# Attention loop over 64 query tiles: score look-ahead raised from two to three, with tile-pool buffer counts rebalanced

A Trainium2 kernel in Tile, reviewed for correctness before it was run.

## The reference

~~~python
import math
import jax
import jax.numpy as jnp
from jax import lax
import numpy as np
D_MODEL = 1024
BATCH = 1
SEQ = 512
DEPTH = 2
GRID_W = 64
CTX_LEN = 256
N_MIXERS = 3
FFN_HIDDEN = -(-8 * D_MODEL // (3 * 256)) * 256
CONV_WIDTH = 3
MLA_HEADS = D_MODEL // 64
MLA_Q_LORA = 3 * D_MODEL // 4
MLA_KV_LORA = D_MODEL // 4
MLA_NOPE = 64
MLA_ROPE = 32
MLA_V = 64
DIFF_HEADS = 8
DIFF_HEAD_DIM = D_MODEL // (2 * DIFF_HEADS)
ROPE_THETA = 10000.0
NORM_EPS = 1e-6
Q_BLOCK = 128
kernel_name = 'hybrid_conv_mla_diffattn_dit_trunk'
def rms_norm(x, g):
    xf = x.astype(jnp.float32)
    y = xf * lax.rsqrt(jnp.mean(xf * xf, axis=-1, keepdims=True) + NORM_EPS)
    return (y * g.astype(jnp.float32)).astype(x.dtype)
def modulate(h, shift, scale):
    return h * (1.0 + scale) + shift
def swiglu(h, w_gate, w_up, w_down):
    return (jax.nn.silu(h @ w_gate) * (h @ w_up)) @ w_down
def axial_rope_tables(rows, rot_dim):
    axis_dim = rot_dim // 2
    inv_freq = ROPE_THETA ** (-jnp.arange(0, axis_dim, 2, dtype=jnp.float32) / axis_dim)
    row = jnp.repeat(jnp.arange(rows, dtype=jnp.float32), GRID_W)
    col = jnp.tile(jnp.arange(GRID_W, dtype=jnp.float32), rows)
    ang_r = row[:, None] * inv_freq
    ang_c = col[:, None] * inv_freq
    ang = jnp.concatenate([ang_r, ang_r, ang_c, ang_c], axis=-1)
    return jnp.cos(ang), jnp.sin(ang)
def apply_axial_rope(x, cos, sin):
    a = x.shape[-1] // 2
    h = a // 2
    xr, xc = x[..., :a], x[..., a:]
    rot = jnp.concatenate([-xr[..., h:], xr[..., :h], -xc[..., h:], xc[..., :h]], axis=-1)
    return x * cos.astype(x.dtype) + rot * sin.astype(x.dtype)
def sweep_query_blocks(block_fn, *qs):
    b, n = qs[0].shape[:2]
    if n % Q_BLOCK or n == Q_BLOCK:
        return block_fn(*qs)
    nb = n // Q_BLOCK
    blocks = tuple(jnp.swapaxes(a.reshape(b, nb, Q_BLOCK, *a.shape[2:]), 0, 1) for a in qs)
    out = lax.map(lambda blk: block_fn(*blk), blocks)
    out = jnp.swapaxes(out, 0, 1)
    return out.reshape(b, n, *out.shape[3:])
def short_conv_mixer(h, w_in, conv_k, conv_b, w_out):
    b_gate, c_gate, u = jnp.split(h @ w_in, 3, axis=-1)
    z = c_gate * u
    pad = CONV_WIDTH // 2
    y = lax.conv_general_dilated(z, conv_k[:, None, :], window_strides=(1,), padding=((pad, pad),),
                                 dimension_numbers=('NWC', 'WIO', 'NWC'), feature_group_count=D_MODEL)
    y = y + conv_b
    return (b_gate * y) @ w_out
def _mla_project(h, cos, sin, with_q, w_in, q_norm_g, w_q_up, kv_norm_g, w_kv_up,
                 qn_nope_g, qn_rope_g, kn_nope_g, kn_rope_g):
    b, n, _ = h.shape
    proj = h @ (w_in if with_q else w_in[:, MLA_Q_LORA:])
    if with_q:
        q_lat, proj = proj[..., :MLA_Q_LORA], proj[..., MLA_Q_LORA:]
    kv_lat, k_pe = proj[..., :MLA_KV_LORA], proj[..., MLA_KV_LORA:]
    kv = (rms_norm(kv_lat, kv_norm_g) @ w_kv_up).reshape(b, n, MLA_HEADS, MLA_NOPE + MLA_V)
    k_nope = rms_norm(kv[..., :MLA_NOPE], kn_nope_g)
    v = kv[..., MLA_NOPE:]
    k_pe = rms_norm(k_pe, kn_rope_g)
    if cos is not None:
        k_pe = apply_axial_rope(k_pe, cos, sin)
    if not with_q:
        return None, None, k_nope, k_pe, v
    q = (rms_norm(q_lat, q_norm_g) @ w_q_up).reshape(b, n, MLA_HEADS, MLA_NOPE + MLA_ROPE)
    q_nope = rms_norm(q[..., :MLA_NOPE], qn_nope_g)
    q_pe = rms_norm(q[..., MLA_NOPE:], qn_rope_g)
    if cos is not None:
        q_pe = apply_axial_rope(q_pe, cos[:, None, :], sin[:, None, :])
    return q_nope, q_pe, k_nope, k_pe, v
def _mla_block(k_nope, k_pe, v):
    scale = (MLA_NOPE + MLA_ROPE) ** -0.5
    def attend(q_nope, q_pe):
        s = (jnp.einsum('bqhd,bkhd->bhqk', q_nope, k_nope)
             + jnp.einsum('bqhr,bkr->bhqk', q_pe, k_pe))
        p = jax.nn.softmax(s.astype(jnp.float32) * scale, axis=-1).astype(v.dtype)
        return jnp.einsum('bhqk,bkhd->bqhd', p, v)
    return attend
def mla_mixer(a_ctx, a_lat, ctx_out, cos, sin, w_in, q_norm_g, w_q_up, kv_norm_g, w_kv_up,
              qn_nope_g, qn_rope_g, kn_nope_g, kn_rope_g, w_out):
    prm = (w_in, q_norm_g, w_q_up, kv_norm_g, w_kv_up, qn_nope_g, qn_rope_g, kn_nope_g, kn_rope_g)
    cq_n, cq_p, ck_n, ck_p, cv = _mla_project(a_ctx, None, None, ctx_out, *prm)
    lq_n, lq_p, lk_n, lk_p, lv = _mla_project(a_lat, cos, sin, True, *prm)
    b, n = a_lat.shape[:2]
    attend_lat = _mla_block(jnp.concatenate([ck_n, lk_n], axis=1),
                            jnp.concatenate([ck_p, lk_p], axis=1),
                            jnp.concatenate([cv, lv], axis=1))
    o_lat = sweep_query_blocks(attend_lat, lq_n, lq_p).reshape(b, n, MLA_HEADS * MLA_V) @ w_out
    o_ctx = None
    if ctx_out:
        o_ctx = sweep_query_blocks(_mla_block(ck_n, ck_p, cv), cq_n, cq_p)
        o_ctx = o_ctx.reshape(b, a_ctx.shape[1], MLA_HEADS * MLA_V) @ w_out
    return o_ctx, o_lat
def _diff_project(h, cos, sin, with_q, w_in, qn_g, kn_g):
    b, n, _ = h.shape
    proj = h @ (w_in if with_q else w_in[:, D_MODEL:])
    parts = jnp.split(proj, 3 if with_q else 2, axis=-1)
    k = rms_norm(parts[-2].reshape(b, n, DIFF_HEADS, 2, DIFF_HEAD_DIM), kn_g)
    v = parts[-1].reshape(b, n, DIFF_HEADS, 2 * DIFF_HEAD_DIM)
    if cos is not None:
        k = apply_axial_rope(k, cos[:, None, None, :], sin[:, None, None, :])
    if not with_q:
        return None, k, v
    q = rms_norm(parts[0].reshape(b, n, DIFF_HEADS, 2, DIFF_HEAD_DIM), qn_g)
    if cos is not None:
        q = apply_axial_rope(q, cos[:, None, None, :], sin[:, None, None, :])
    return q, k, v
def _diff_block(k, v, lam):
    scale = DIFF_HEAD_DIM ** -0.5
    k1, k2 = k[..., 0, :], k[..., 1, :]
    def attend(q):
        s1 = jnp.einsum('bqhd,bkhd->bhqk', q[..., 0, :], k1).astype(jnp.float32) * scale
        s2 = jnp.einsum('bqhd,bkhd->bhqk', q[..., 1, :], k2).astype(jnp.float32) * scale
        p = jax.nn.softmax(s1, axis=-1) - lam * jax.nn.softmax(s2, axis=-1)
        return jnp.einsum('bhqk,bkhe->bqhe', p.astype(v.dtype), v)
    return attend
def diff_mixer(a_ctx, a_lat, ctx_out, cos, sin, lam_init, w_in, qn_g, kn_g,
               lq1, lk1, lq2, lk2, sub_g, w_out):
    lam = (jnp.exp(jnp.sum(lq1.astype(jnp.float32) * lk1.astype(jnp.float32)))
           - jnp.exp(jnp.sum(lq2.astype(jnp.float32) * lk2.astype(jnp.float32))) + lam_init)
    cq, ck, cv = _diff_project(a_ctx, None, None, ctx_out, w_in, qn_g, kn_g)
    lq, lk, lv = _diff_project(a_lat, cos, sin, True, w_in, qn_g, kn_g)
    def finish(o):
        o = rms_norm(o, sub_g) * (1.0 - lam_init)
        return o.reshape(o.shape[0], o.shape[1], D_MODEL) @ w_out
    attend_lat = _diff_block(jnp.concatenate([ck, lk], axis=1), jnp.concatenate([cv, lv], axis=1), lam)
    o_lat = finish(sweep_query_blocks(attend_lat, lq))
    o_ctx = finish(sweep_query_blocks(_diff_block(ck, cv, lam), cq)) if ctx_out else None
    return o_ctx, o_lat
def setup_inputs(seed: int = 0) -> dict:
    key = jax.random.key(seed)
    ks = iter(jax.random.split(key, 40))
    def nrm(shape, scale):
        return jax.random.normal(next(ks), shape, jnp.float32) * scale
    def gain(shape):
        return 1.0 + 0.02 * jax.random.normal(next(ks), shape, jnp.float32)
    n_a, n_b, n_c = (len(range(k, DEPTH, N_MIXERS)) for k in range(N_MIXERS))
    d, f = D_MODEL, FFN_HIDDEN
    return {
        'x': nrm((BATCH, SEQ, d), 1.0),
        'c': nrm((BATCH, d), 1.0),
        'ctx': nrm((BATCH, CTX_LEN, d), 1.0),
        'c_ctx': nrm((d,), 1.0),
        'norm_mix_g': gain((DEPTH, d)),
        'norm_ffn_g': gain((DEPTH, d)),
        'mod_w': nrm((DEPTH, d, 6 * d), 0.5 * d ** -0.5),
        'mod_b': nrm((DEPTH, 6 * d), 0.02),
        'ffn_w_gate': nrm((DEPTH, d, f), d ** -0.5),
        'ffn_w_up': nrm((DEPTH, d, f), d ** -0.5),
        'ffn_w_down': nrm((DEPTH, f, d), f ** -0.5),
        'conv_w_in': nrm((n_a, d, 3 * d), d ** -0.5),
        'conv_k': nrm((n_a, CONV_WIDTH, d), CONV_WIDTH ** -0.5),
        'conv_b': nrm((n_a, d), 0.02),
        'conv_w_out': nrm((n_a, d, d), d ** -0.5),
        'mla_w_in': nrm((n_b, d, MLA_Q_LORA + MLA_KV_LORA + MLA_ROPE), d ** -0.5),
        'mla_q_norm_g': gain((n_b, MLA_Q_LORA)),
        'mla_w_q_up': nrm((n_b, MLA_Q_LORA, MLA_HEADS * (MLA_NOPE + MLA_ROPE)), MLA_Q_LORA ** -0.5),
        'mla_kv_norm_g': gain((n_b, MLA_KV_LORA)),
        'mla_w_kv_up': nrm((n_b, MLA_KV_LORA, MLA_HEADS * (MLA_NOPE + MLA_V)), MLA_KV_LORA ** -0.5),
        'mla_qn_nope_g': gain((n_b, MLA_NOPE)),
        'mla_qn_rope_g': gain((n_b, MLA_ROPE)),
        'mla_kn_nope_g': gain((n_b, MLA_NOPE)),
        'mla_kn_rope_g': gain((n_b, MLA_ROPE)),
        'mla_w_out': nrm((n_b, MLA_HEADS * MLA_V, d), (MLA_HEADS * MLA_V) ** -0.5),
        'diff_w_in': nrm((n_c, d, 3 * d), d ** -0.5),
        'diff_qn_g': gain((n_c, DIFF_HEAD_DIM)),
        'diff_kn_g': gain((n_c, DIFF_HEAD_DIM)),
        'diff_lq1': nrm((n_c, DIFF_HEAD_DIM), 0.1),
        'diff_lk1': nrm((n_c, DIFF_HEAD_DIM), 0.1),
        'diff_lq2': nrm((n_c, DIFF_HEAD_DIM), 0.1),
        'diff_lk2': nrm((n_c, DIFF_HEAD_DIM), 0.1),
        'diff_sub_g': gain((n_c, 2 * DIFF_HEAD_DIM)),
        'diff_w_out': nrm((n_c, d, d), d ** -0.5),
    }
def reference(x, c, ctx, c_ctx, norm_mix_g, norm_ffn_g, mod_w, mod_b, ffn_w_gate, ffn_w_up, ffn_w_down,
              conv_w_in, conv_k, conv_b, conv_w_out,
              mla_w_in, mla_q_norm_g, mla_w_q_up, mla_kv_norm_g, mla_w_kv_up,
              mla_qn_nope_g, mla_qn_rope_g, mla_kn_nope_g, mla_kn_rope_g, mla_w_out,
              diff_w_in, diff_qn_g, diff_kn_g, diff_lq1, diff_lk1, diff_lq2, diff_lk2, diff_sub_g, diff_w_out):
    n_lat = x.shape[1]
    rows = n_lat // GRID_W
    cos_mla, sin_mla = axial_rope_tables(rows, MLA_ROPE)
    cos_diff, sin_diff = axial_rope_tables(rows, DIFF_HEAD_DIM)
    silu_c = jax.nn.silu(c)
    silu_cctx = jax.nn.silu(c_ctx)
    h_lat, h_ctx = x, ctx
    for i in range(DEPTH):
        kind, slot = i % N_MIXERS, i // N_MIXERS
        last = i == DEPTH - 1
        sh1, sc1, g1, sh2, sc2, g2 = jnp.split((silu_c @ mod_w[i] + mod_b[i])[:, None, :], 6, axis=-1)
        a_lat = modulate(rms_norm(h_lat, norm_mix_g[i]), sh1, sc1)
        need_ctx_in = not (last and kind == 0)
        if need_ctx_in:
            csh1, csc1, cg1, csh2, csc2, cg2 = jnp.split(silu_cctx @ mod_w[i] + mod_b[i], 6, axis=-1)
            a_ctx = modulate(rms_norm(h_ctx, norm_mix_g[i]), csh1, csc1)
        if kind == 0:
            o_lat = short_conv_mixer(a_lat, conv_w_in[slot], conv_k[slot], conv_b[slot], conv_w_out[slot])
            o_ctx = None if last else short_conv_mixer(a_ctx, conv_w_in[slot], conv_k[slot], conv_b[slot],
                                                       conv_w_out[slot])
        elif kind == 1:
            o_ctx, o_lat = mla_mixer(a_ctx, a_lat, not last, cos_mla, sin_mla,
                                     mla_w_in[slot], mla_q_norm_g[slot], mla_w_q_up[slot],
                                     mla_kv_norm_g[slot], mla_w_kv_up[slot],
                                     mla_qn_nope_g[slot], mla_qn_rope_g[slot],
                                     mla_kn_nope_g[slot], mla_kn_rope_g[slot], mla_w_out[slot])
        else:
            lam_init = 0.8 - 0.6 * math.exp(-0.3 * i)
            o_ctx, o_lat = diff_mixer(a_ctx, a_lat, not last, cos_diff, sin_diff, lam_init,
                                      diff_w_in[slot], diff_qn_g[slot], diff_kn_g[slot],
                                      diff_lq1[slot], diff_lk1[slot], diff_lq2[slot], diff_lk2[slot],
                                      diff_sub_g[slot], diff_w_out[slot])
        h_lat = h_lat + g1 * o_lat
        h_lat = h_lat + g2 * swiglu(modulate(rms_norm(h_lat, norm_ffn_g[i]), sh2, sc2),
                                    ffn_w_gate[i], ffn_w_up[i], ffn_w_down[i])
        if not last:
            h_ctx = h_ctx + cg1 * o_ctx
            h_ctx = h_ctx + cg2 * swiglu(modulate(rms_norm(h_ctx, norm_ffn_g[i]), csh2, csc2),
                                         ffn_w_gate[i], ffn_w_up[i], ffn_w_down[i])
    return h_lat
_drawn_inputs = setup_inputs
def setup_inputs(seed=0):
    import zlib
    import numpy as np
    out = dict(_drawn_inputs(seed))
    spreads = {}
    factors = {'ctx': 6.031,
     'norm_mix_g': 4.44,
     'norm_ffn_g': 22.414,
     'conv_b': 40.728,
     'mla_q_norm_g': 42.394,
     'mla_kv_norm_g': 47.364,
     'mla_qn_nope_g': 48.391,
     'mla_qn_rope_g': 64.0,
     'mla_kn_nope_g': 60.196,
     'mla_kn_rope_g': 64.0}
    for name, (base, spread) in spreads.items():
        noise = np.random.default_rng([zlib.crc32(name.encode()), seed]).standard_normal(out[name].shape)
        drawn = base * np.exp(spread * noise) if base else spread * noise
        out[name] = jnp.asarray(drawn.astype(out[name].dtype))
    for name, factor in factors.items():
        out[name] = (out[name] * factor).astype(out[name].dtype)
    return out
~~~

## The kernel before

This version passed the check below.

Parts that the change does not touch are left out, as marked.

~~~python
import math
from contextlib import ExitStack
import numpy as np
import concourse.bass as bass
import concourse.tile as tile
from concourse import mybir
from concourse.masks import make_identity
from concourse._compat import with_exitstack
F32 = mybir.dt.float32
F32R = mybir.dt.float32r
I32 = mybir.dt.int32
AF = mybir.ActivationFunctionType
ALU = mybir.AluOpType
AX = mybir.AxisListType
PSUM = bass.MemoryType.PSUM
P = 128
D = 1024
ND = D // P
TL, TC = 512, 256
T = TL + TC
LAT, CTX = slice(0, TL), slice(TL, T)
HA, HB = slice(0, TL // 2), slice(TL // 2, TL)
STREAMS = (CTX, LAT)
FF = 2816
NJ = FF // P
QL, KVL = 768, 256
NH, DN, DR, DV = 16, 64, 32, 64
DH = DN + DR
NT = T // P
NTL = TL // P
EPS = 1e-6
UMAX = 1024
URGENT = 200
GROUPS = [(0, 2), (2, 6), (6, 10), (10, 14), (14, 18), (18, 22)]
V_NMIX, V_NFFN, V_MODB, V_CK, V_CB, V_QG, V_KVG, V_CT = 0, 16, 32, 128, 152, 160, 166, 168
V_QN, V_KN = 184, 185
V_ALL = 186
R_QN, R_QR, R_KN, R_KR, R_C, R_CC = 0, 64, 96, 160, 192, 1216
R_ALL = 2240
# ... lines 40 to 42 left out
def tile_trunk(ctx, tc, hT, cols, rows, rope, mod0, modw, cin, cout, gu, dn0, dn1, dnt, kvin, qin,
# ... lines 44 to 46 left out
    base = ctx.enter_context(tc.tile_pool(name="base", bufs=1))
    stH = ExitStack()
    hid = stH.enter_context(tc.tile_pool(name="hid", bufs=1))
    ones = base.tile([P, 1], F32, name="ones")
    nc.gpsimd.memset(ones, 1.0 / D)
    ident = base.tile([P, P], F32, name="ident")
    make_identity(nc, ident)
    col = base.tile([P, V_ALL], F32, name="col")
    nc.sync.dma_start(out=col, in_=cols)
    h = base.tile([P, ND, TL], F32, name="h")
    M = base.tile([P, 2, 2, 6, ND], F32, name="M")
    G = base.tile([P, 2, 2, 2, ND], F32, name="G")
    rowb = base.tile([P, R_C], F32, name="rowb")
    nc.gpsimd.dma_start(out=rowb, in_=rows[0:R_C].partition_broadcast(P))
    rtab = base.tile([P, 2, 2, NTL, DR], F32, name="rtab")
    gq = base.tile([P, 1], F32, name="gq")
    nc.gpsimd.dma_start(out=rtab[:, 0], in_=rope)
    nc.gpsimd.tensor_scalar(out=gq, in0=col[:, V_QN:V_QN + 1], scalar1=DH ** -0.5, scalar2=None, op0=ALU.mult)
    nc.gpsimd.tensor_tensor(out=gq, in0=gq, in1=col[:, V_KN:V_KN + 1], op=ALU.mult)
    for i, off in ((1, R_KR), (0, R_QR)):
        g = rowb[:, off:off + DR]
        nc.gpsimd.tensor_tensor(out=rtab[:, i, 0], in0=rtab[:, 0, 0],
                                in1=g.unsqueeze(1).to_broadcast([P, NTL, DR]), op=ALU.mult)
        for b in range(2):
            nc.gpsimd.tensor_tensor(
                out=rtab[:, i, 1].rearrange("p t (a b e) -> p t a b e", a=2, b=2)[:, :, :, b],
                in0=rtab[:, 0, 1].rearrange("p t (a b e) -> p t a b e", a=2, b=2)[:, :, :, b],
                in1=g.rearrange("p (a b e) -> p a b e", a=2, b=2)[:, :, 1 - b].unsqueeze(1)
                .to_broadcast([P, NTL, 2, DR // 4]), op=ALU.mult)
    def vcol(off, n):
        return col[:, off:off + n]
    def modb(layer):
        return col[:, V_MODB + 48 * layer:V_MODB + 48 * layer + 48].rearrange("p (s j) -> p s j", s=6)
    nhalf = base.tile([P, 24], F32, name="nhalf")
# ... lines 81 to 94 left out
    def table(func, x):
        d = base.tile([P, 1], F32, tag="dummy", name="dummy")
# ... lines 97 to 103 left out
    class Stream:
# ... lines 105 to 114 left out
        def pump(self):
            while self.issued < len(self.loads) and sum(self.left[i] > 0 for i in self.tiles) < self.nraw:
                ap, n = self.loads[self.issued]
                r = self.raw.tile([P, UMAX], F32, tag="wr", name="wr")
# ... lines 119 to 130 left out
        def split(self, eng=None):
# ... lines 132 to 136 left out
            w = dest() if dest else self.hl.tile([P, 2, 512], F32R, tag="wh", name="wh")
# ... lines 138 to 207 left out
    class Norm:
# ... lines 209 to 213 left out
        def scratch(self, tag):
            return self.tmp.tile([P, 3 * P], F32, tag="c", name=tag, bufs=4)
        def sq(self, j, st):
            n = width(st)
            if j == 0:
                nc.scalar.activation(out=self.acc[:, st], in_=self.hof(j, st), func=AF.Square)
            else:
                t = self.scratch("sq")
                nc.scalar.activation(out=t[:, :n], in_=self.hof(j, st), func=AF.Square)
                (nc.gpsimd if self.l == 0 and self.s == 0 and st is CTX else nc.vector).tensor_tensor(out=self.acc[:, st], in0=self.acc[:, st], in1=t[:, :n], op=ALU.add)
        def ms(self, st):
            n = width(st) // P
            ms = self.ps.tile([P, TL], F32, tag="ps", name="ms")
# ... lines 227 to 229 left out
            x = self.tmp.tile([P, 3, 4], F32, tag="rs", name="rs")
# ... lines 231 to 233 left out
        def rb(self, st, keep=None):
            n = width(st)
            rb = self.ps.tile([P, TL], F32, tag="ps", name="rb")
# ... lines 237 to 266 left out
    def first_units(W, n, ah, al, pspool, norm, early, whole=None):
        ws = [W.get() for _ in range(n)]
        full = [pspool.tile([P, TL], F32, tag="ps", name="pu") for _ in range(n)]
        res = [{LAT.start: p} for p in full]
        for e, st in enumerate(early):
            for i in range(n):
                if st is CTX:
                    res[i][CTX.start] = pspool.tile([P, TL], F32, tag="ps", name="pu")
# ... lines 275 to 285 left out
    def unit(W, ah, al, pspool, streams):
        w = W.get()
        res = {}
        for st in streams:
            res[st.start] = pspool.tile([P, TL], F32, tag="ps", name="pu")
            unit_mm(res[st.start], w, ah, al, st)
        return res
    class Down:
        def __init__(self, W, groups, pspool, streams, upd):
            self.W, self.groups, self.ps, self.streams, self.upd = W, groups, pspool, streams, upd
        def args(self, gi):
            K = self.groups[gi][1] - self.groups[gi][0]
            mper = 8 // K
            return K, mper, mper * P
        def mtile(self, w, m, st, chunks, K, mper, cols):
            ps = self.ps.tile([P, TL], F32, tag="ps", name="pd")
# ... lines 302 to 313 left out
        def k_outer(self, gi, ws, chunks, st, ms, late=1):
            K, mper, cols = self.args(gi)
            n = width(st)
            part = [self.ps.tile([P, TL], F32, tag="ps", name="pk")[:, :n] for _ in ms]
# ... lines 318 to 327 left out
        def last_two(self, gi, chunks, norm, ah, al, late=1):
# ... lines 329 to 331 left out
            for m in range(4):
                norm.sq(m, CTX)
            for m in range(4, 8):
                self.mtile(ws[m // mper], m, CTX, chunks, K, mper, cols)
                norm.sq(m, CTX)
            for prev, st in ((CTX, HA), (HA, HB)):
                for m in range(8):
                    self.mtile(ws[m // mper], m, st, chunks, K, mper, cols)
                    norm.sq(m, st)
                    if m == 1:
                        norm.ms(prev)
# ... lines 343 to 361 left out
    HX, HY = slice(0, T // 2), slice(T // 2, T)
    def fast_pair(W, X, pspool, cnew, sg, h1, h2, split, mid, hook=lambda step: None, halved=False):
        n = width(h1)
        def bank():
            return [pspool.tile([P, TL], F32, tag="ps", name="pf")[:, :n] for _ in range(2)]
# ... lines 367 to 388 left out
        A = bank()
# ... lines 390 to 434 left out
    MID = (4, 6, 10, 14, 18, NJ)
# ... lines 436 to 452 left out
    psA = stPA.enter_context(tc.tile_pool(name="psA", bufs=8, space=PSUM))
    stE = ExitStack()
    early = stE.enter_context(tc.tile_pool(name="early", bufs=1, side="right"))
    wraw = stA.enter_context(tc.tile_pool(name="wrawA", bufs=5))
    whl = stA.enter_context(tc.tile_pool(name="whlA", bufs=6))
    tmp = stA.enter_context(tc.tile_pool(name="tmpA", bufs=2))
    one = stA.enter_context(tc.tile_pool(name="oneA", bufs=1))
    late = {}
    W = Stream(wraw, whl, 5, 5)
    def hc_new():
        return hid.tile([P, 2, T], F32R, tag="hc", name="hc", bufs=6)
    def wt_late():
        return early.tile([P, 2, UMAX], F32R, tag="t1", name="wlast")
# ... lines 466 to 473 left out
    ffn_loads(W, 0, dn0, lambda: late["op"].tile([P, 2, UMAX], F32R, tag="o", name="wlast"))
# ... lines 475 to 478 left out
    t1c = early.tile([P, 3072], F32, tag="t1", name="t1c")
    t2c = early.tile([P, 3072], F32, tag="t2", name="t2c")
    t4c = early.tile([P, 3072], F32, tag="t4", name="t4c")
# ... lines 482 to 491 left out
    hctx = one.tile([P, ND, TC], F32, tag="hctx", name="hctx")
    def hof(j, st):
        return hctx[:, j, :] if st is CTX else h[:, j, st]
    cs = one.tile([P, ND, 2], F32, name="cs")
# ... lines 496 to 498 left out
    sqs = one.tile([P, ND, T], F32, tag="a1", name="sqs")
    turn = {"sq": 0, "u": 0}
    def scratch0(tag):
        turn[tag] += 1
        return sqs[:, turn[tag] % 8] if tag == "sq" else u0[turn[tag] % 2]
    norm = Norm(0, 0, hof, acc, tmp, psA, scratch0)
    for i in range(4):
        nc.sync.dma_start(out=hctx[:, 2 * i:2 * i + 2], in_=hT[:, 2 * i:2 * i + 2, CTX])
        nc.sync.dma_start(out=h[:, 2 * i:2 * i + 2], in_=hT[:, 2 * i:2 * i + 2, LAT])
        for j in (2 * i, 2 * i + 1):
            for st in STREAMS:
                norm.sq(j, st)
    mws = {}
    def mod0_load(q):
        for c in range(4):
            if q % 2 and c > 1:
                mw = modr[c - 2].rearrange("p (k g n) -> p k g n", k=2, g=4)
            else:
                mw = hid.tile([P, 2, 4, P], F32, tag="hc", name="mw", bufs=6)
# ... lines 518 to 520 left out
    def mod0_mm(q, cs_):
        if 0 in cs_:
            psm[q] = psA.tile([P, TL], F32, tag="ps", name="psm")
# ... lines 524 to 528 left out
    def mod0_apply(q):
        nc.vector.tensor_copy(out=mrow, in_=psm[q][:, :P])
        psmt = psA.tile([P, TL], F32, tag="ps", name="psmt")
# ... lines 532 to 540 left out
    ah = one.tile([P, ND, T], F32R, tag="a0", name="ah")
    al = one.tile([P, ND, T], F32R, tag="a1", name="al")
# ... lines 543 to 548 left out
    pw = psA.tile([P, TL], F32, tag="ps", name="warm")
# ... lines 550 to 562 left out
    pu = [{st.start: psA.tile([P, TL], F32, tag="ps", name="pu") for st in STREAMS} for _ in range(3)]
# ... lines 564 to 589 left out
    cb = early.tile([P, 2, D], F32, name="cb")
# ... lines 591 to 596 left out
    def mod_step(n, pool_=False):
        for _ in range(n):
# ... lines 599 to 601 left out
            if pool_:
                r = hid.tile([P, T * 2], F32, tag="hc", name="mr", bufs=6)[:, :D]
                jk = hid.tile([P, T * 2], F32, tag="hc", name="mj", bufs=6)[:, :D] if ns == 2 else r
# ... lines 605 to 662 left out
    ah = one.tile([P, ND, T], F32R, tag="a0", name="ah")
    al = one.tile([P, ND, T], F32R, tag="a1", name="al")
# ... lines 665 to 670 left out
    def sg_new():
        return hid.tile([P, 2, T], F32, tag="hc", name="sg", bufs=6)
# ... lines 673 to 679 left out
    tt = {i: early.tile([P, 2, 4, T // 2], F32R, tag=f"t{i}", name=f"t{i}") for i in (1, 2, 4)}
    def c_new():
        return tmp.tile([P, 3 * P], F32, tag="c", name="c", bufs=4)
# ... lines 683 to 686 left out
    for k in range(4):
# ... lines 688 to 693 left out
        nc.vector.tensor_tensor(out=b11, in0=b11, in1=b12, op=ALU.subtract)
        combo(b11, tt[1][:, 0, k], tt[1][:, 1, k])
        nc.vector.scalar_tensor_tensor(out=b22, in0=b11, scalar=-1.0, in1=b22, op0=ALU.mult, op1=ALU.subtract)
        combo(b22, tt[2][:, 0, k], tt[2][:, 1, k])
        nc.vector.scalar_tensor_tensor(out=b21, in0=b22, scalar=-1.0, in1=b21, op0=ALU.mult, op1=ALU.subtract)
        combo(b21, tt[4][:, 0, k], tt[4][:, 1, k])
    units.append(unit(W, ah, al, psA, STREAMS))
    sg = sg_new()
# ... lines 702 to 710 left out
    X = {"b11": (ah[:, K1, HX], al[:, K1, HX]), "b21": (ah[:, K2, HX], al[:, K2, HX]),
         "b22": (ah[:, K2, HY], al[:, K2, HY]), "t3": (ah[:, K1, HY], al[:, K1, HY]),
         **{f"t{i}": (tt[i][:, 0], tt[i][:, 1]) for i in (1, 2, 4)}}
    gi = 0
    for j in range(2, NJ, 2):
# ... lines 716 to 724 left out
    op = ctx.enter_context(tc.tile_pool(name="op", bufs=1, side="right"))
    stW = ExitStack()
    wkv = stW.enter_context(tc.tile_pool(name="wkv", bufs=1, side="right", reuse_waits="tile"))
    stK = ExitStack()
    kwp = stK.enter_context(tc.tile_pool(name="kwp", bufs=1, side="right", reuse_waits="tile"))
    late["op"] = op
    late["kw"] = lambda u: (kwp.tile([P, 2, 576], F32R, tag="kw", name="kw", bufs=2) if u < 2 else
                            hc_new().rearrange("p a b -> p (a b)")[:, :1152].rearrange("p (a n) -> p a n", a=2))
    acc = kwp.tile([P, T], F32, name="acc1")
    norm = Norm(1, 0, hof, acc, tmp, psA)
    ah = one.tile([P, ND, T], F32R, tag="a0", name="ah")
    al = one.tile([P, ND, T], F32R, tag="a1", name="al")
    down.last_two(5, [chunks.pop(k) for k in range(*GROUPS[5])], norm, ah, al, 2)
    o = op.tile([P, ND, TL], F32, tag="o", name="o")
# ... lines 739 to 750 left out
    NKV = KVL + DR
    kvraw = one.tile([P, NT, NKV], F32, tag="hctx", name="kvraw")
    kst = op.tile([P, 3, NT, 2], F32, name="kst")
# ... lines 754 to 756 left out
    def kv_evac(t):
        nc.scalar.copy(out=kvraw[:, t], in_=kps[t][:, :NKV])
        sqt = tmp.tile([P, 3 * P], F32, tag="c", name="sqt", bufs=4)
        nc.scalar.activation(out=sqt[:, :KVL], in_=kps[t][:, :KVL], func=AF.Square, scale=KVL ** -0.5,
                             accum_out=kst[:, 0, t, 0:1])
        nc.scalar.activation(out=sqt[:, KVL:NKV], in_=kps[t][:, KVL:NKV], func=AF.Square, scale=DR ** -0.5,
                             accum_out=kst[:, 0, t, 1:2])
    def kv_proj(ts_):
        for t in ts_:
            kps[t] = psA.tile([P, TL], F32, tag="ps", name="kps")
# ... lines 767 to 781 left out
    kpe = op.tile([P, NT, DR], F32, name="kpe")
    def halves(x):
        return x.rearrange("p t (a b e) -> p t a b e", a=2, b=2)
    def kv_norm(ts_):
# ... lines 786 to 795 left out
        if n == 2:
            nc.gpsimd.tensor_tensor(out=kpe[:, sl], in0=pe,
                                    in1=rowb[:, R_KR:R_KR + DR].unsqueeze(1).to_broadcast([P, n, DR]), op=ALU.mult)
        else:
            tt = tmp.tile([P, 3 * P], F32, tag="c", name="u", bufs=4)[:, :NTL * DR].rearrange("p (t d) -> p t d", d=DR)
            for b in range(2):
                nc.gpsimd.tensor_tensor(out=halves(tt)[:, :, :, b], in0=halves(pe)[:, :, :, 1 - b],
                                        in1=halves(rtab[:, 1, 1])[:, :, :, b], op=ALU.mult)
            nc.gpsimd.tensor_tensor(out=kpe[:, sl], in0=pe, in1=rtab[:, 1, 0], op=ALU.mult)
            nc.gpsimd.tensor_tensor(out=kpe[:, sl], in0=kpe[:, sl], in1=tt, op=ALU.add)
        for c in range(2):
            pt = psA.tile([P, TL], F32, tag="ps", name="pt")
# ... lines 808 to 815 left out
    qst = op.tile([P, 3, 4, 4], F32, name="qst")
    for blk in range(3):
        qw = [W.get() for _ in range(2)]
        for t in range(4):
            ps = psA.tile([P, TL], F32, tag="ps", name="qps")
# ... lines 821 to 824 left out
            sqt = tmp.tile([P, 3 * P], F32, tag="c", name="sqt", bufs=4)
# ... lines 826 to 838 left out
    qns = [hid.tile([P, 2, T], F32R, tag="hc", name="hc", bufs=6).rearrange("p a b -> p (a b)")
# ... lines 840 to 842 left out
    def q_norm():
        for c in range(6):
            pt = psA.tile([P, TL], F32, tag="ps", name="pt")
            for t in range(4):
                nc.tensor.transpose(pt[:, tok(t)], qraw[t][:, c * P:(c + 1) * P], ident)
            g = vcol(V_QG, 6)[:, c:c + 1]
            nc.scalar.activation(out=qn_h[c], in_=pt, func=AF.Identity, scale=g)
            nc.vector.scalar_tensor_tensor(out=qn_l[c], in0=pt, scalar=g, in1=qn_h[c].bitcast(F32),
                                           op0=ALU.mult, op1=ALU.subtract)
    stK.close()
    stA.close()
    stB = ExitStack()
    def pool(st, name, bufs=1, **kw):
        return st.enter_context(tc.tile_pool(name=name, bufs=bufs, reuse_waits="tile", **kw))
    wrawB = pool(stB, "wrawB", 1)
    whlB = pool(stB, "whlB", 1)
    bE = pool(stB, "bE", 1)
    bL = pool(stB, "bL", 2)
    bgq = []
    def bg(n):
        for _ in range(min(n, len(bgq))):
            bgq.pop(0)[1]()
    def flush(tag):
        while any(t == tag for t, _ in bgq):
            bg(1)
    def defer(tag, f, *args, **kw):
        bgq.append((tag, lambda: f(*args, **kw)))
    wdma, wsplit = {}, {}
    boot = [True]
    def side():
        return nc.vector if boot[0] else nc.gpsimd
    def rsqrt_s(x):
        if boot[0]:
            rsqrt_v(x[:, 1], x[:, 0], x[:, 2])
        else:
            rsqrt(x[:, 1], x[:, 0])
    def w_dma(key, ap, n, bufs):
        r = (wkv if n == 512 else wrawB).tile([P, n], F32, tag=f"r{n}", name="wrb", bufs=bufs)
        nc.sync.dma_start(out=r, in_=ap)
        wdma[key] = r
    def w_split(key, n, bufs):
        r = wdma.pop(key)
        w = (wkv if n == 512 else whlB).tile([P, 2, n], F32R, tag=f"w{n}", name="whb", bufs=bufs)
        nc.scalar.copy(out=w[:, 0], in_=r)
        nc.vector.tensor_tensor(out=w[:, 1], in0=r, in1=w[:, 0].bitcast(F32), op=ALU.subtract)
        wsplit[key] = w
    def kv_load(p):
        return [lambda: w_dma(("kv", p), kvup[p], 512, 1), lambda: w_split(("kv", p), 512, 2)]
    def q_load(g, u):
        return [lambda: w_dma(("q", g, u), qup[3 * g + u], 768, 2), lambda: w_split(("q", g, u), 768, 3)]
    for f in kv_load(0) + q_load(0, 0) + q_load(0, 1) + q_load(0, 2) + kv_load(1):
        f()
    kcats = [bE.tile([P, NT, 2, DN], F32, name=f"kcat{i}") for i in range(2)]
    khs = [bL.tile([P, 2, T], F32R, name=f"kh{i}", bufs=1) for i in range(2)]
    vt = {}
    qcat = {}
    kq = {}
    def bcast(x, shape):
        return x.unsqueeze(len(shape) - 1).to_broadcast(shape)
    def kv_pieces(p):
        w = {}
        def piece(t):
            if t == 0:
                w[0] = wsplit.pop(("kv", p))
                vt[p] = bL.tile([P, NT, 2, P], F32R, tag="v", name="v", bufs=3)
                w[1] = bE.tile([P, NT, 2, DN], F32, tag="ksq", name="ksq")
            ps = getp()
            for e in range(2):
                out_ = ps[:, 256 * e:256 * e + 256]
                tt = tok(t + e)
                for c in range(2):
                    wh, wl = wtile(w[0], 256, c, slice(0, 256))
                    nc.tensor.matmul(out_, kvn[c][:, 0, tt], wh, start=c == 0, stop=False)
                    nc.tensor.matmul(out_, kvn[c][:, 1, tt], wh, start=False, stop=False)
                    nc.tensor.matmul(out_, kvn[c][:, 0, tt], wl, start=False, stop=c == 1)
            v4 = ps.rearrange("p (t e s d) -> p t e s d", t=2, e=2, s=2)
            vv = vt[p][:, t:t + 2]
            nc.scalar.copy(out=vv[:, :, :, :DV], in_=v4[:, :, :, 1])
            nc.scalar.activation(out=w[1][:, t:t + 2], in_=v4[:, :, :, 0], func=AF.Square, scale=DN ** -0.5)
            nc.scalar.copy(out=kcats[p % 2][:, t:t + 2], in_=v4[:, :, :, 0])
            nc.vector.tensor_tensor(out=vv[:, :, :, DV:], in0=v4[:, :, :, 1], in1=vv[:, :, :, :DV].bitcast(F32),
                                    op=ALU.subtract)
        def fin():
            tag = ("kv", p)
            x = bE.tile([P, 3, NT, 2], F32, tag="kx", name="kx", bufs=2)
            kc = kcats[p % 2]
            defer(tag, nc.vector.tensor_reduce, out=x[:, 0], in_=w[1], axis=AX.X, op=ALU.add)
            defer(tag, side().tensor_scalar, out=x[:, 0], in0=x[:, 0], scalar1=EPS, scalar2=1.0, op0=ALU.add,
                  op1=ALU.mult)
            defer(tag, rsqrt_s, x)
            defer(tag, side().tensor_tensor, out=kc, in0=kc, in1=bcast(x[:, 1], [P, NT, 2, DN]), op=ALU.mult)
        return [lambda t=t: piece(t) for t in range(0, NT, 2)] + [fin]
    def q_pieces(g):
        w = {}
        def piece(t, u):
            if t == 0 and u == 0:
                qcat[g] = bE.tile([P, NTL, 4, DH], F32, tag="qcat", name="qcat", bufs=2)
                w[1] = bE.tile([P, 3, 2, NTL, 4], F32, tag="qx", name="qx", bufs=2)
            if u == 0:
                w["ps"] = getp()[:, :384]
            out_ = w["ps"]
            for c in (2 * u, 2 * u + 1):
                wh, wl = wtile(wsplit["q", g, u], 384, c % 2, slice(0, 384))
                nc.tensor.matmul(out_, qn_h[c][:, tok(t)], wh, start=c == 0, stop=False)
                nc.tensor.matmul(out_, qn_l[c][:, tok(t)], wh, start=False, stop=False)
                nc.tensor.matmul(out_, qn_h[c][:, tok(t)], wl, start=False, stop=c == 5)
            if u < 2:
                return
            v4 = out_.rearrange("p (e d) -> p e d", e=4)
            sq = bE.tile([P, 4, DH], F32, tag="qsq", name="qsq", bufs=2)
            nc.scalar.activation(out=sq[:, :, :DN], in_=v4[:, :, :DN], func=AF.Square, scale=DN ** -0.5)
            nc.scalar.activation(out=sq[:, :, DN:], in_=v4[:, :, DN:], func=AF.Square, scale=DR ** -0.5)
            nc.scalar.copy(out=qcat[g][:, t], in_=v4)
            defer(("q", g), nc.vector.tensor_reduce, out=w[1][:, 0, 0, t], in_=sq[:, :, :DN], axis=AX.X, op=ALU.add)
            defer(("q", g), nc.vector.tensor_reduce, out=w[1][:, 0, 1, t], in_=sq[:, :, DN:], axis=AX.X, op=ALU.add)
        def fin(t0):
            x = w[1][:, :, :, t0:t0 + 2]
            defer(("q", g), side().tensor_scalar, out=x[:, 0], in0=x[:, 0], scalar1=EPS, scalar2=1.0,
                  op0=ALU.add, op1=ALU.mult)
            defer(("q", g), rsqrt_s, x)
            for t in (t0, t0 + 1):
                scale(t)
        def scale(t):
            y = w[1][:, 1, :, t]
            qn = qcat[g][:, t, :, :DN]
            qp = qcat[g][:, t, :, DN:]
            for e in range(4):
                defer(("q", g), side().tensor_scalar, out=qn[:, e], in0=qn[:, e], scalar1=y[:, 0, e:e + 1],
                      scalar2=1.0, op0=ALU.mult, op1=ALU.mult)
            def rot():
                nc.gpsimd.tensor_tensor(out=qp, in0=qp, in1=bcast(y[:, 1], [P, 4, DR]), op=ALU.mult)
                tt = bE.tile([P, 4, DR], F32, tag="rt", name="rt", bufs=2)
                for b in range(2):
                    nc.gpsimd.tensor_tensor(
                        out=halves(tt)[:, :, :, b], in0=halves(qp)[:, :, :, 1 - b],
                        in1=rtab[:, 0, 1, t].rearrange("p (a b e) -> p a b e", a=2, b=2)[:, :, b].unsqueeze(1)
                        .to_broadcast([P, 4, 2, 8]), op=ALU.mult)
                nc.gpsimd.tensor_tensor(out=qp, in0=qp,
                                        in1=rtab[:, 0, 0, t].unsqueeze(1).to_broadcast([P, 4, DR]), op=ALU.mult)
                nc.gpsimd.tensor_tensor(out=qp, in0=qp, in1=tt, op=ALU.add)
            defer(("q", g), rot)
        return [[lambda t=t, u=u: piece(t, u) for u in range(3)] for t in range(NTL)], \
            [lambda: fin(0), lambda: fin(2)]
    def k_evac(pt, t0, t1, dst):
        n = (t1 - t0) * P
        sl = slice(t0 * P, t1 * P)
        rows_ = slice(0, dst.shape[0])
        nc.scalar.copy(out=dst[:, 0, sl], in_=pt[rows_, :n])
        nc.vector.tensor_tensor(out=dst[:, 1, sl], in0=pt[rows_, :n], in1=dst[:, 0, sl].bitcast(F32),
                                op=ALU.subtract)
    def qk_pieces(hd):
        def qpiece():
            flush(("q", hd // 4))
            kq[hd] = (khs[hd % 2], bL.tile([P, 2, TL], F32R, tag="qh", name="qh"))
            pt = getp()
            for t in range(NTL):
                nc.tensor.transpose(pt[:DH, tok(t)], qcat[hd // 4][:, t, hd % 4], ident)
            dst = kq[hd][1]
            nc.scalar.activation(out=dst[:DH, 0], in_=pt[:DH], func=AF.Copy, scale=gq[:DH])
            nc.vector.scalar_tensor_tensor(out=dst[:DH, 1], in0=pt[:DH], scalar=gq[:DH], in1=dst[:DH, 0].bitcast(F32),
                                           op0=ALU.mult, op1=ALU.subtract)
        def kpiece(t0, t1):
            flush(("kv", hd // 2))
            pt = getp()
            for t in range(t0, t1):
                nc.tensor.transpose(pt[:DN, tok(t - t0)], kcats[(hd // 2) % 2][:, t, hd % 2], ident)
            k_evac(pt, t0, t1, khs[hd % 2][:DN])
        return [qpiece, lambda: kpiece(0, 4), lambda: kpiece(4, 6)]
    psP = [psA, "ps"]
    def getp():
        return psP[0].tile([P, TL], F32, tag=psP[1], name="pp")
    kvp = {p: kv_pieces(p) for p in range(8)}
    qp_ = {g: q_pieces(g) for g in range(4)}
    qkp = {hd: qk_pieces(hd) for hd in range(NH)}
    def boot_run(fs):
        for f in fs:
            f()
            bg(99)
    for f in kvp[0][:3]:
        f()
    q_norm()
    stPA.close()
    psS = pool(stB, "psS", 2, space=PSUM)
    psP[:] = [pool(stB, "psP", 4, space=PSUM), "pp"]
    for t in (0, 1):
        boot_run(qp_[0][0][t])
    boot_run([qp_[0][1][0], kvp[0][3]])
    for t0, t1 in ((0, 4), (4, 6)):
        pt = getp()
        for t in range(t0, t1):
            nc.tensor.transpose(pt[:DR, tok(t - t0)], kpe[:, t], ident)
        for kh in khs:
            k_evac(pt, t0, t1, kh[DN:DH])
    for t in (2, 3):
        boot_run(qp_[0][0][t])
    boot_run([qp_[0][1][1]])
    table(AF.Exp, kcats[0][:, 0, 0, 0:1])
    for u in range(3):
        boot_run(q_load(1, u))
    boot_run(kvp[1])
    boot_run(qp_[1][0][0] + qp_[1][0][1])
    boot_run(qkp[0])
    agenda = {}
    def plan(i, slot, f):
        agenda.setdefault((max(i, 0), slot), []).append(f)
    for p in range(2, 8):
        ld = kv_load(p)
        plan(8 * p - 17, "L", ld[0])
        plan(8 * p - 15, "E", ld[1])
        for t in range(3):
            plan(8 * p - 12 + 2 * t, "L", kvp[p][t])
        plan(8 * p - 8, "E", kvp[p][3])
    for g in range(2, 4):
        i0 = 16 * g - 24
        for u in range(3):
            ld = q_load(g, u)
            plan(i0 - 4 + u, "L", ld[0])
            plan(i0 - 1 + u, "E", ld[1])
            for t in range(NTL):
                plan(i0 + 8 * (t // 2) + ((1, 2, 3), (5, 6, 6))[t % 2][u], "B", qp_[g][0][t][u])
        for f in range(2):
            plan(i0 + 7 + 8 * f, "B", qp_[g][1][f])
    for hd in range(1, NH):
        for i in range(3):
            plan(4 * hd - 5 + i, "B", qkp[hd][i])
    for u in range(3):
        plan(51 + 4 * u, "L", lambda u=u: w_dma(("wo", u), wo3[u], 768, 2))
        plan(54 + 4 * u, "E", lambda u=u: w_split(("wo", u), 768, 3))
    live = {}
    NI = NH * 4
    AHEAD = 2
    def s_mm(i):
        hd, t = divmod(i, 4)
        kh, qh = kq[hd]
        ps = psS.tile([P, 2 * TL], F32, tag="s", name="s")
        for sl in (LAT, CTX):
            nc.tensor.matmul(ps[:, sl], qh[:DH, 0, tok(t)], kh[:DH, 0, sl], start=True, stop=False)
            nc.tensor.matmul(ps[:, sl], qh[:DH, 1, tok(t)], kh[:DH, 0, sl], start=False, stop=False)
            nc.tensor.matmul(ps[:, sl], qh[:DH, 0, tok(t)], kh[:DH, 1, sl], start=False, stop=True)
        x = bL.tile([P, 4], F32, tag="sx", name="sx", bufs=4)
        pr = bL.tile([P, T], F32, tag="pr", name="pr", bufs=3)
        nc.vector.tensor_reduce(out=x[:, 0:1], in_=ps[:, :T], axis=AX.X, op=ALU.max, negate=True)
        live[i] = (ps, x, pr)
    def s_exp(i):
        ps, x, pr = live[i]
        nc.scalar.activation(out=pr, in_=ps[:, :T], func=AF.Exp, bias=x[:, 0:1], accum_out=x[:, 1:2])
    def s_norm(i):
        ps, x, pr = live[i]
        nc.vector.reciprocal(out=x[:, 2:3], in_=x[:, 1:2])
        nc.gpsimd.tensor_scalar(out=pr, in0=pr, scalar1=x[:, 2:3], scalar2=1.0, op0=ALU.mult, op1=ALU.mult)
    def t_hi(i, b):
        pr = live[i][2]
        if i % 2 == 0 and b == 0:
            live["pt", i // 2] = bL.tile([P, 2, NT, 2 * P], F32R, tag="pt", name="pt")
        pt = live["pt", i // 2]
        q = slice((i % 2) * P, (i % 2 + 1) * P)
        ps = getp()[:, :3 * P].rearrange("p (e q) -> p e q", e=3)
        for e in range(3):
            nc.tensor.transpose(ps[:, e], pr[:, tok(3 * b + e)], ident)
        nc.scalar.copy(out=pt[:, 0, 3 * b:3 * b + 3, q], in_=ps)
        return lambda: nc.vector.tensor_tensor(out=pt[:, 1, 3 * b:3 * b + 3, q], in0=ps,
                                               in1=pt[:, 0, 3 * b:3 * b + 3, q].bitcast(F32), op=ALU.subtract)
    def pv_step(pair):
        hd, qh = divmod(pair, 2)
        pt = live["pt", pair]
        ps = getp()[:, :2 * P]
        v = vt[hd // 2][:, :, hd % 2]
        for t in range(NT):
            if t:
                nc.tensor.matmul(ps[:DV], v[:, t, :DV], pt[:, 1, t], start=False, stop=False)
            nc.tensor.matmul(ps, v[:, t], pt[:, 0, t], start=t == 0, stop=t == NT - 1)
            if t == 0:
                nc.tensor.matmul(ps[:DV], v[:, t, :DV], pt[:, 1, t], start=False, stop=False)
        t2 = bL.tile([P, 2 * P], F32, tag="ot", name="ot", bufs=1)
        nc.scalar.copy(out=t2[:DV], in_=ps[DV:])
        r0 = DV * (hd % 2)
        nc.vector.tensor_tensor(out=o[r0:r0 + DV, hd // 2, 2 * P * qh:2 * P * qh + 2 * P], in0=ps[:DV],
                                in1=t2[:DV], op=ALU.add)
    def run_slot(i, s):
        for f in agenda.pop((i, s), []):
            f()
    for i in range(AHEAD):
        s_mm(i)
        s_exp(i)
        s_norm(i)
    boot_run([qp_[1][1][0]] + qp_[1][0][2] + qp_[1][0][3] + [qp_[1][1][1]])
    boot[0] = False
    stM = ExitStack()
    stM.enter_context(tc.manual_schedule(engines={mybir.EngineType.DVE}))
    for i in range(NI + 2):
        j = i + AHEAD
        run_slot(i, "L")
        if i < NI:
            t_hi(i, 0)()
        if j < NI:
            s_mm(j)
        if i < NI:
            lo = t_hi(i, 1)
            if j < NI:
                s_exp(j)
            lo()
        run_slot(i, "B")
        bg(1)
        run_slot(i, "E")
        if j < NI:
            s_norm(j)
        bg(4)
        if i >= 3 and i % 2 == 1:
            pv_step((i - 3) // 2)
    stM.close()
    stB.close()
    stW.close()
    stH.close()
    stC = ExitStack()
    hid = pool(stC, "hidC", 1)
    actC = pool(stC, "actC", 1)
    ahC = actC.tile([P, ND, TL], F32R, name="ahC")
    alC = actC.tile([P, ND, TL], F32R, name="alC")
    t2 = actC.tile([P, 2, 4, TL // 2], F32R, name="t2")
    oneC = pool(stC, "oneC", 1)
    tmpC = pool(stC, "tmpC", 2)
    wrawC = pool(stC, "wrawC", 7)
    whlC = pool(stC, "whlC", 9)
    psC = pool(stC, "psC", 8, space=PSUM)
    WC = Stream(wrawC, whlC, 7, 7)
    def hc_newC():
        return hid.tile([P, 2, TL], F32R, tag="hc", name="hc", bufs=6)
    def c_newC():
        return tmpC.tile([P, 2 * P], F32, tag="c", name="c", bufs=8)
    WC.std(wo3[3], 768)
    for m in range(3, ND):
        WC.std(wout[m - 3], 1024)
    ffn_loads(WC, 1, dn1)
    table(AF.Silu, live[NI - 1][1][:, 2:3])
    accC = oneC.tile([P, TL], F32, name="accC")
    oc = []
    oct_ = oneC.tile([P, 2, 2, TL], F32R, tag="t1", name="oc3")
    for c in range(ND):
        oc.append(hc_newC() if c < 6 else oct_[:, c - 6])
        nc.scalar.copy(out=oc[c][:, 0], in_=o[:, c])
        nc.vector.tensor_tensor(out=oc[c][:, 1], in0=o[:, c], in1=oc[c][:, 0].bitcast(F32), op=ALU.subtract)
    norm = Norm(1, 1, hof, accC, tmpC, psC, lambda tag: c_newC())
    upd = updater(1, 2)
    def wo_w(m, k):
        if m >= 3:
            return wtile(ws[m], P, k, M8)
        if k < 6:
            return wtile(wsplit["wo", m], P, k, M8)
        return wtile(wtail, P, 2 * m + k - 6, M8)
# ... lines 1192 to 1199 left out
    pss = [psC.tile([P, TL], F32, tag="ps", name="pw") for _ in range(4)]
# ... lines 1201 to 1203 left out
    for i in range(4):
        upd(i, LAT, pss[i])
        norm.sq(i, HA)
        norm.sq(i, HB)
    af = op.tile([P, ND, TL], F32, tag="o", name="af")
    WC.eng = nc.gpsimd
    ws = {}
    for st in (HA, HB):
        for i in range(4):
            if st is HA:
                ws[4 + i] = WC.get()
            ps = psC.tile([P, TL], F32, tag="ps", name="pw")
            wo_mm(ps[:, :width(st)], 4 + i, range(ND), st)
            upd(4 + i, st, ps[:, :width(st)])
            norm.sq(4 + i, st)
            if st is HB and i == 0:
                norm.ms(HA)
# ... lines 1221 to 1238 left out
    B = {(k, n): af[:, (K1, K2)[k], (HA, HB)[n]] for k in range(2) for n in range(2)}
    t1 = oneC.tile([P, 2, 4, TL // 2], F32R, tag="t1", name="t1")
    t4 = oneC.tile([P, 2, 4, TL // 2], F32R, name="t4")
# ... lines 1242 to 1244 left out
    sg = tmpC.tile([P, 2, TL], F32, tag="sg", name="sg")
# ... lines 1246 to 1262 left out
    XC = {"b11": (ahC[:, K1, HA], alC[:, K1, HA]), "b21": (ahC[:, K2, HA], alC[:, K2, HA]),
# ... lines 1264 to 1266 left out
    for j in range(2, NJ, 2):
# ... lines 1268 to 1271 left out
        sg = tmpC.tile([P, 2, TL], F32, tag="sg", name="sg")
# ... lines 1273 to 1276 left out
def layout(x, c, ctx, c_ctx, norm_mix_g, norm_ffn_g, mod_w, mod_b, ffn_w_gate, ffn_w_up, ffn_w_down,
# ... lines 1278 to 1289 left out
    def coltiles(w, m):
        K, N = w.shape
        return w.reshape(K // P, P, N // m, m).transpose(2, 1, 0, 3)
    def down_units(w, k, m):
        K, N = w.shape
# ... lines 1295 to 1302 left out
    r["rows"] = cc(np.concatenate([mla_qn_nope_g[0], mla_qn_rope_g[0], mla_kn_nope_g[0], mla_kn_rope_g[0],
                                   c[0], c_ctx]))
    axis = DR // 2
    inv = (np.float32(10000.0) ** (-np.arange(0, axis, 2, dtype=np.float32) / np.float32(axis))).astype(np.float32)
    pos = np.arange(TL)
    rr = (pos // 64).astype(np.float32)[:, None] * inv
    rc = (pos % 64).astype(np.float32)[:, None] * inv
    ang = np.concatenate([rr, rr, rc, rc], -1)
    sign = np.repeat(np.array([-1, 1, -1, 1], np.float32), DR // 4)
    tab = np.stack([np.cos(ang), np.sin(ang) * sign], 0).astype(np.float32)
    r["rope"] = cc(tab.reshape(2, NTL, P, DR).transpose(2, 0, 1, 3))
    r["mod0"] = cc(mod_w[0, :, :2 * D].reshape(4, 2, P, 2, 4, 256).transpose(4, 0, 2, 1, 3, 5)
                   .reshape(4, 4, P, 2, 4, P))
# ... lines 1316 to 1337 left out
_INS = ["hT", "cols", "rows", "rope", "mod0", "modw", "cin", "cout", "gu", "dn0", "dn1", "dnt", "kvin", "qin",
        "kvup", "qup", "wo3", "wout"]
def kernel(**inputs):
# ... lines 1341 to 1345 left out
    for name in _INS:
        arrays[f"in_{name}"] = data[name]
        args.append(nc.dram_tensor(f"in_{name}", data[name].shape, F32, kind="ExternalInput").ap())
    args.append(nc.dram_tensor("out_0", (ND, P, TL), F32, kind="ExternalOutput").ap())
# ... lines 1350 to 1355 left out
~~~

## The change

The change computes scores and exponentials three query tiles ahead of the transpose and value stages, so that TensorE has more independent work while softmax statistics and normalisation finish. `pr` and `sx` each gain one buffer to hold the extra tile in flight. `qsq` and `rt` drop to one buffer each to recover SBUF, since their contents are consumed soon after they are produced.

~~~diff
--- before.py
+++ after.py
@@ -948,9 +948,9 @@
                 nc.tensor.matmul(out_, qn_h[c][:, tok(t)], wl, start=False, stop=c == 5)
             if u < 2:
                 return
             v4 = out_.rearrange("p (e d) -> p e d", e=4)
-            sq = bE.tile([P, 4, DH], F32, tag="qsq", name="qsq", bufs=2)
+            sq = bE.tile([P, 4, DH], F32, tag="qsq", name="qsq", bufs=1)
             nc.scalar.activation(out=sq[:, :, :DN], in_=v4[:, :, :DN], func=AF.Square, scale=DN ** -0.5)
             nc.scalar.activation(out=sq[:, :, DN:], in_=v4[:, :, DN:], func=AF.Square, scale=DR ** -0.5)
             nc.scalar.copy(out=qcat[g][:, t], in_=v4)
             defer(("q", g), nc.vector.tensor_reduce, out=w[1][:, 0, 0, t], in_=sq[:, :, :DN], axis=AX.X, op=ALU.add)
@@ -970,9 +970,9 @@
                 defer(("q", g), side().tensor_scalar, out=qn[:, e], in0=qn[:, e], scalar1=y[:, 0, e:e + 1],
                       scalar2=1.0, op0=ALU.mult, op1=ALU.mult)
             def rot():
                 nc.gpsimd.tensor_tensor(out=qp, in0=qp, in1=bcast(y[:, 1], [P, 4, DR]), op=ALU.mult)
-                tt = bE.tile([P, 4, DR], F32, tag="rt", name="rt", bufs=2)
+                tt = bE.tile([P, 4, DR], F32, tag="rt", name="rt", bufs=1)
                 for b in range(2):
                     nc.gpsimd.tensor_tensor(
                         out=halves(tt)[:, :, :, b], in0=halves(qp)[:, :, :, 1 - b],
                         in1=rtab[:, 0, 1, t].rearrange("p (a b e) -> p a b e", a=2, b=2)[:, :, b].unsqueeze(1)
@@ -1069,19 +1069,19 @@
         plan(51 + 4 * u, "L", lambda u=u: w_dma(("wo", u), wo3[u], 768, 2))
         plan(54 + 4 * u, "E", lambda u=u: w_split(("wo", u), 768, 3))
     live = {}
     NI = NH * 4
-    AHEAD = 2
+    AHEAD = 3
     def s_mm(i):
         hd, t = divmod(i, 4)
         kh, qh = kq[hd]
         ps = psS.tile([P, 2 * TL], F32, tag="s", name="s")
         for sl in (LAT, CTX):
             nc.tensor.matmul(ps[:, sl], qh[:DH, 0, tok(t)], kh[:DH, 0, sl], start=True, stop=False)
             nc.tensor.matmul(ps[:, sl], qh[:DH, 1, tok(t)], kh[:DH, 0, sl], start=False, stop=False)
             nc.tensor.matmul(ps[:, sl], qh[:DH, 0, tok(t)], kh[:DH, 1, sl], start=False, stop=True)
-        x = bL.tile([P, 4], F32, tag="sx", name="sx", bufs=4)
-        pr = bL.tile([P, T], F32, tag="pr", name="pr", bufs=3)
+        x = bL.tile([P, 4], F32, tag="sx", name="sx", bufs=5)
+        pr = bL.tile([P, T], F32, tag="pr", name="pr", bufs=4)
         nc.vector.tensor_reduce(out=x[:, 0:1], in_=ps[:, :T], axis=AX.X, op=ALU.max, negate=True)
         live[i] = (ps, x, pr)
     def s_exp(i):
         ps, x, pr = live[i]
~~~

## The check

The check is the build for the chip, then a run in the instruction-level simulator with its race detector on. The run must end, and the outputs must be finite and agree with the reference within bounds. The ways it can end:

A. it passes
B. a data race: two accesses to the same memory (SBUF, PSUM or DRAM) that nothing orders, a PSUM bank conflict among them
C. a semaphore race: a wait that different increments can meet, or an increment or clear that is not ordered with a wait and can change what the wait sees
D. deadlock or hang: instructions wait on each other for ever, whether the build finds the cycle, the simulator stops, or the run times out
E. NaN or inf turns up in an output or on the way
F. wrong values: finite, but they differ from the reference by more than the check allows
G. a read of memory that was never written or still holds another tile's data, or an access out of bounds
H. the build refuses the kernel: no space, an operand or instruction that the hardware rules do not allow, or a check of the builder such as low-precision accumulation
I. the chip stops the program with an error

## The review, before the run

**Least trusted place: the K operand of `s_mm` against the agenda.** `AHEAD` fixes the iteration in which a head's first scores are issued. The agenda fixes the iteration in which that head's Q and K are built. Only the first has moved.

- In iteration i, `s_mm(j)` with j = i + 3 runs before `run_slot(i, "B")`.
- The pieces are placed by `plan(4 * hd - 5 + i, "B", qkp[hd][i])`: `qpiece` at 4hd-5, `kpiece(0, 4)` at 4hd-4, `kpiece(4, 6)` at 4hd-3.
- The first score tile of head hd is j = 4hd. With `AHEAD = 2` it ran at i = 4hd-2, one iteration after the last K piece. With 3 it runs at i = 4hd-3, before the "B" slot of that same iteration.
- `kpiece(4, 6)` writes columns 512..767 of `khs[hd % 2][:DN]`, which is exactly `CTX`. `s_mm` reads `kh[:DH, 0, CTX]` and `kh[:DH, 1, CTX]`.

For head 1, `max(i, 0)` clamps the slots to 0, 0, 1. At i = 1, `s_mm(4)` finds `kq[1]` present and columns 0..511 written. The only earlier writer of `khs[1]` columns 512..767 is the rope fill into `kh[DN:DH]`. `boot_run(qkp[0])` writes only `khs[0]`. So partitions 0..63 of the CTX columns have no writer yet in this tile.

Tile's dependencies follow code order. The later `k_evac` becomes a write-after-read behind the matmul, so nothing can pull it forward. This is therefore an ordered read of unwritten bytes, not a race.

What lies there: `stB` reuses the space of the closed `stA`. By the visible sizes `khs[1]` starts about 55 KB into that region, where `oneA` or `tmpA` tiles lived. The simulator should refuse bytes that still belong to an earlier tile. Bytes never written at all it should refuse too. For hd >= 2 the same place holds head hd-2's context keys, which would be finite and wrong for the first query tile of each head.

**`qsq` with one buffer.** The two reduces are deferred, so backlog matters. For g = 2, the u = 2 pieces run at i = 11, 14, 19, 22. `fin(0)` queues 12 entries at 15 and the kv `fin` queues 4 at 16. Five pops per iteration empty the queue by 18. Each pair of reduces is popped in its own iteration, before the next write of `qsq`. g = 3 repeats this 16 iterations later. In the boot, `boot_run` drains after every piece. Safe.

**`rt` with one buffer.** All writers and readers sit inside one `rot()` on GpSimd, and tracked dependencies order successive calls. Safe.

**`pr` with four.** `s_exp(i+3)` writes the slot of `pr(i-1)`, whose transposes were issued in iteration i-1. Safe. **`sx` with five:** In the loop, `x` is last used in `s_norm(j)` of its own iteration. Safe.

**PSUM.** `psS` holds 2 × 2 banks and `psP` 4, which fills the eight banks the Trainium skill's PSUM page gives. The third prologue tile waits for `s_exp(0)`, already issued. No slot cycle follows, and the manual DVE order matches code order.

**Other K and Q lifetimes.** `qpiece` at 4hd-5 still precedes the read. `khs[hd % 2]` is overwritten at 4hd-4, after head hd-2's last `s_mm`. `vt` and `pv_step` are unchanged.

**SBUF space.** Added: 3072 + 32 bytes. Freed: 1536 + 512. Net growth is 1056 bytes per partition. The visible live tiles sum to about 212,480 bytes against roughly 208 KiB (212,992) usable, per the SBUF page of the Trainium skill. This is tight, and omitted lines could hold more, so a refusal by the allocator is possible. The two trims suggest that the budget was fitted.

**Numerics, shapes, dtypes.** Unchanged.

The repair would be to move the `qkp` plan one iteration earlier, with head 1's clamped last piece at 0.

Chances: A 3%, B 2%, C 1%, D 3%, E 8%, F 9%, G 66%, H 7%, I 1%.

Forecast: G.

## The result

The version read memory that it had not written, or went out of bounds.

~~~text
RuntimeError: Attempt to read data for sbuf tensor kh1_8499 (id: 729) accessed memory that's potentially conflicting with
  - hctx_111 (line 492, id: 19)
  - kvraw_7796 (line 752, id: 666)
~~~

## The repair

A later version passed the same check. Against the failing version:

~~~diff
--- before.py
+++ after.py
@@ -1058,19 +1058,19 @@
             ld = q_load(g, u)
             plan(i0 - 4 + u, "L", ld[0])
             plan(i0 - 1 + u, "E", ld[1])
             for t in range(NTL):
                 plan(i0 + 8 * (t // 2) + ((1, 2, 3), (5, 6, 6))[t % 2][u], "B", qp_[g][0][t][u])
         for f in range(2):
             plan(i0 + 7 + 8 * f, "B", qp_[g][1][f])
     for hd in range(1, NH):
         for i in range(3):
-            plan(4 * hd - 5 + i, "B", qkp[hd][i])
+            plan(4 * hd - 6 + i, "B", qkp[hd][i])
     for u in range(3):
         plan(51 + 4 * u, "L", lambda u=u: w_dma(("wo", u), wo3[u], 768, 2))
         plan(54 + 4 * u, "E", lambda u=u: w_split(("wo", u), 768, 3))
     live = {}
     NI = NH * 4
     AHEAD = 3
     def s_mm(i):
         hd, t = divmod(i, 4)
         kh, qh = kq[hd]
~~~

## Why

**The fault.** Two constants set the distance between building a head's keys and reading them. `AHEAD` fixes when `s_mm` reads `khs`; `plan(4 * hd - 5 + i, "B", qkp[hd][i])` fixes when `k_evac` writes it. The change moved only the first.

For head hd, the three pieces sit in the "B" slots of trips 4hd-5, 4hd-4 and 4hd-3. The last one, `kpiece(4, 6)`, writes columns 512 to 767 of `khs[hd % 2][:DN]`, which is the `CTX` slice. The head's first score tile is j = 4hd. Since `j = i + AHEAD`, it is issued in trip 4hd-2 with the old value, one trip after the last write. With `AHEAD = 3` it is issued in trip 4hd-3. There `s_mm(j)` stands in the loop body before `run_slot(i, "B")`, so the read precedes the write in code order.

**How the message arises.** The prologue runs `s_mm(0)` to `s_mm(2)`, trip 0 runs `s_mm(3)`, and trip 1 runs `s_mm(4)`, the first tile of head 1. `max(i, 0)` puts head 1's pieces in trips 0, 0 and 1, so at that point:

- `kq[1]` exists, because `qpiece` ran in trip 0.
- Columns 0 to 511 of `khs[1][:DN]` are written, by `kpiece(0, 4)` in trip 0.
- Columns 512 to 767 are written only on rows `DN:DH`, by the boot fill from `kpe`. `boot_run(qkp[0])` filled `khs[0]`, not `khs[1]`.

The loop `for sl in (LAT, CTX)` therefore gets through `LAT` and reads rows 0 to 63 of `CTX` before anything has written them in this tile. The tool names the tile read as `kh1_8499`. The two owners it lists, `hctx_111` and `kvraw_7796`, share tag `hctx` in pool `oneA`, which `stA.close()` released before `bL` was opened over the space. Those bytes still carried the old tiles' ownership.

This is an ordered read. Dependencies follow code order, so the later `k_evac` waits behind the matmul and no semaphore is missing.

**The repair.** `plan(4 * hd - 6 + i, "B", qkp[hd][i])` moves all three pieces of heads 2 to 15 one trip earlier, and those of head 1 as far as `max(i, 0)` allows. The last K piece lands in trip 4hd-4, before the read in 4hd-3. For head 1 all three clamp to trip 0, before `s_mm(4)` in trip 1.

It is a cure, not a silencing. For heads 2 to 15 the same arithmetic held, and there the columns not yet rewritten would have contained the context keys of head hd-2. Those bytes belong to the current tile, so an ownership check would not object; the values would simply be wrong. The run stopped before it got that far, but the moved line corrects those heads as well.

The earlier writes stay safe. Head hd-2's last `s_mm` is issued in trip 4hd-8, and `khs[hd % 2]` is first rewritten in trip 4hd-5.

The repaired version keeps `AHEAD = 3`, and its diff touches none of the new counts for `qsq`, `rt`, `pr` and `sx`. Since it passes, those counts and the SBUF space were not at fault.

**Not settled.** The message gives neither the instruction nor the columns. That it is the `CTX` matmul of `s_mm(4)` comes from the trip count.

## On a chip

Yes, by the code: on a chip the matmuls would consume whatever those bytes held, with nothing shown that would stop them. Head 1's first query tile would be scored against leftovers of earlier tiles in rows 0 to 63 of its 256 context keys, and the first query tile of each of heads 2 to 15 would be scored against head hd-2's context keys. This is not run on a chip and rests on the code alone.

## The review in hindsight

The review named the fault, the tile and the letter. The deciding step was to place producer and consumer on one axis: "With 3 it runs at i = 4hd-3, before the "B" slot of that same iteration." Checking the order inside the trip mattered, because both events carry the same trip number.

The second step was to work out the clamped case, head 1. It showed that the first failing read finds bytes never written in this tile, not an earlier head's keys, and this separates G from F. The review's guess that "`oneA` or `tmpA` tiles lived" there was borne out for `oneA`: `hctx` and `kvraw` are both in that pool.

The review's closing suggestion, to move the `qkp` plan one iteration earlier, matches the repair that passed. Its checks of the smaller and larger buffer counts also agree with that pass, since the repair leaves those counts as they were.

## What to carry to other kernels

When a look-ahead constant grows, list every schedule that produces what the advanced stage reads, and recompute the last write and first read in trip numbers and in order within the trip. Dependencies inferred from code order cannot help when the reader comes first in the code: they only make the late writer wait. Work the clamped first trips separately. Where one tile is allocated once and rewritten every round, as `khs` is, an ownership check can object to a read before the first write, but later early reads find an older round's data, so one reported read may stand for wrong values in later rounds too.
